# A change to a kernel

A Trainium2 kernel in Tile. Each change is traced through the code before it is run; then its result is given, and at the end why.

## The inputs

From the reference program:

~~~python
D_MODEL = 1024
BATCH = 1
SEQ = 512
DEPTH = 2
N_META = 16
CHUNK = 64
SUB = 16
RET_HEADS = 4
RET_DK = 128
RET_DV = 128
GLA_HEADS = 4
GLA_DK = 64
GLA_DV = 128
GLA_GATE_RANK = 16
GLA_TAU = 16.0
D_FF = 2816
CONV_W = 3
ROPE_BASE = 10000.0
EPS = 1e-6
RET_QK = RET_HEADS * RET_DK
RET_V = RET_HEADS * RET_DV
GLA_QK = GLA_HEADS * GLA_DK
GLA_V = GLA_HEADS * GLA_DV
D_MIX = RET_V + GLA_V
IN_SPLITS = (RET_QK, RET_QK, RET_V, RET_V, GLA_QK, GLA_QK, GLA_V, GLA_V, GLA_GATE_RANK)
IN_WIDTH = 2 * RET_QK + 2 * RET_V + 2 * GLA_QK + 2 * GLA_V + GLA_GATE_RANK
kernel_name = "hybrid_retention_gla_convffn"
_drawn_inputs = setup_inputs
def setup_inputs(seed: int = 0) -> dict:
    key = jax.random.key(seed)
    ks = jax.random.split(key, 18)
    nrm = lambda k, shape, s: jax.random.normal(k, shape, jnp.float32) * s
    gain = lambda k, shape: 1.0 + 0.02 * jax.random.normal(k, shape, jnp.float32)
    return {
        "x": nrm(ks[0], (BATCH, SEQ, D_MODEL), 1.0),
        "meta_tokens": nrm(ks[1], (N_META, D_MODEL), 1.0),
        "pre_mix_norm": gain(ks[2], (DEPTH, D_MODEL)),
        "w_in": nrm(ks[3], (DEPTH, D_MODEL, IN_WIDTH), D_MODEL ** -0.5),
        "gla_gate_w2": nrm(ks[4], (DEPTH, GLA_GATE_RANK, GLA_QK), GLA_GATE_RANK ** -0.5),
        "gla_gate_b": nrm(ks[5], (DEPTH, GLA_QK), 0.1),
        "ret_norm_w": gain(ks[6], (DEPTH, RET_V)),
        "gla_norm_w": gain(ks[7], (DEPTH, GLA_V)),
        "w_out": nrm(ks[8], (DEPTH, D_MIX, D_MODEL), D_MIX ** -0.5),
        "post_mix_norm": gain(ks[9], (DEPTH, D_MODEL)),
        "pre_ffn_norm": gain(ks[10], (DEPTH, D_MODEL)),
        "ffn_up": nrm(ks[11], (DEPTH, D_MODEL, 2 * D_FF), D_MODEL ** -0.5),
        "ffn_conv_w": nrm(ks[12], (DEPTH, CONV_W, 2 * D_FF), CONV_W ** -0.5),
        "ffn_conv_b": nrm(ks[13], (DEPTH, 2 * D_FF), 0.02),
        "ffn_down": nrm(ks[14], (DEPTH, D_FF, D_MODEL), D_FF ** -0.5),
        "post_ffn_norm": gain(ks[15], (DEPTH, D_MODEL)),
    }
def setup_inputs(seed=0):
    import zlib
    import numpy as np
    out = dict(_drawn_inputs(seed))
    spreads = {}
    factors = {'ret_norm_w': 2.885, 'gla_norm_w': 3.08, 'post_ffn_norm': 2.822}
    for name, (base, spread) in spreads.items():
        noise = np.random.default_rng([zlib.crc32(name.encode()), seed]).standard_normal(out[name].shape)
        drawn = base * np.exp(spread * noise) if base else spread * noise
        out[name] = __import__('jax').numpy.asarray(drawn.astype(out[name].dtype))
    for name, factor in factors.items():
        out[name] = (out[name] * factor).astype(out[name].dtype)
    return out
~~~

## The kernel

This version passes the check below.

~~~python
import math
from contextlib import ExitStack
import concourse.bass as bass
import concourse.tile as tile
from concourse import mybir
from concourse._compat import with_exitstack
F16 = mybir.dt.float16
F32 = mybir.dt.float32
U8 = mybir.dt.uint8
AF = mybir.ActivationFunctionType
ALU = mybir.AluOpType
P = 128
NMETA = 16
SEQ = 512
L = NMETA + SEQ
D = 1024
KD = D // P
DEPTH = 2
INW = 3600
DFF = 2816
KF = DFF // P
NH = 4
EPS = 1e-6
TAU = 16.0
ROPE_BASE = 10000.0
CHUNKS = [(0, 128), (128, 128), (256, 128), (384, 128), (512, 16)]
SPLIT = 256
LEVELS = [64, 32, 16, 8, 4, 2, 1]
WX = [400, 272, 144, 16]
SX = 8.0
SW = 128.0
SA = 8.0
IXW = 1.0 / (SX * SW)
IW = 1.0 / SW
IAW = 1.0 / (SA * SW)
C_RQ, C_RK, C_RV, C_RG, C_GQ, C_GK, C_GV, C_GR, C_GA = 0, 512, 1024, 1536, 2048, 2304, 2560, 3072, 3584
R_PRE, R_POST, R_PREF, R_POSTF, R_RET, R_GLA, R_GB = 0, 16, 32, 48, 64, 72, 80
NROW = 84
class Block:
    def __init__(self, kern, src, nk, cols, width, tag):
        self.kern, self.src, self.nk, self.cols, self.width = kern, src, nk, cols, width
        self.tag = tag
        self.done = False
    def fetch(self):
        if self.done:
            return
        self.done = True
        nc = self.kern.nc
        n = sum(w for _, w in self.cols)
        st = self.kern.stage.tile([P, self.nk * n], F32, tag="stage", name="st")
        stv = st.rearrange("p (k c) -> p k c", k=self.nk)
        off = 0
        for c0, w in self.cols:
            nc.sync.dma_start(stv[:, :, off : off + w], self.src[:, c0 : c0 + w].rearrange("(k p) c -> p k c", p=P))
            off += w
        self.units = []
        for o in range(0, n, self.width):
            w = min(self.width, n - o)
            u = self.kern.wpool.tile([P, 2, self.nk, w], F16, tag="unit", name="unit")
            s = stv[:, :, o : o + w]
            nc.scalar.activation(u[:, 0], s, AF.Copy, scale=SW)
            nc.vector.scalar_tensor_tensor(out=u[:, 1], in0=s, scalar=SW, in1=u[:, 0], op0=ALU.mult, op1=ALU.subtract)
            self.units.append(u)
class Kern:
    def __init__(self, ctx, tc, a):
        self.tc, self.nc, self.a = tc, tc.nc, a
        nc = self.nc
        pool = lambda name, bufs, **kw: ctx.enter_context(tc.tile_pool(name=name, bufs=bufs, **kw))
        self.const = pool("const", 1)
        self.stage = pool("stage", 2)
        self.wpool = pool("wpool", 12)
        self.gen = pool("gen", 42)
        self.small = pool("small", 4)
        self.pmm = pool("pmm", 3, space=bass.MemoryType.PSUM)
        self.pmx = pool("pmx", 5, space=bass.MemoryType.PSUM)
        self.bg = []
    def spawn(self, gen):
        self.bg.append(gen)
    def tick(self, n=1):
        for _ in range(n):
            while self.bg:
                gen = self.bg.pop(0)
                try:
                    next(gen)
                except StopIteration:
                    continue
                self.bg.append(gen)
                break
    def drain(self):
        while self.bg:
            self.tick()
    def g(self, shape, dt=F32, name="g"):
        return self.gen.tile(shape, dt, tag="g", name=name)
    def sm(self, shape, name, dt=F32, bufs=None):
        return self.small.tile(shape, dt, tag=name, name=name, **({"bufs": bufs} if bufs else {}))
    def mm(self, shape, name="mm"):
        return self.pmm.tile(shape, F32, tag="mm", name=name)
    def mx(self, shape, name="mx"):
        return self.pmx.tile(shape, F32, tag="mx", name=name)
    def constants(self):
        nc, a, c = self.nc, self.a, self.const
        self.ident = c.tile([P, P], F32, name="ident")
        nc.sync.dma_start(self.ident, a["c_ident"])
        rows = [self.g([P, P], F32, "rows") for i in range(5)]
        r0 = rows[0]
        for nm, off in (("pre_mix_norm", R_PRE), ("post_mix_norm", R_POST), ("pre_ffn_norm", R_PREF), ("post_ffn_norm", R_POSTF),
                        ("ret_norm_w", R_RET), ("gla_norm_w", R_GLA), ("gla_gate_b", R_GB)):
            n = 2 * a[nm].shape[1] // P
            nc.scalar.dma_start(r0[off : off + n, :], a[nm].rearrange("l (t p) -> (l t) p", p=P))
        nc.scalar.dma_start(rows[1][:88, :], a["ffn_conv_b"].rearrange("l (t p) -> (l t) p", p=P))
        cw = a["ffn_conv_w"].rearrange("l i (t p) -> (l i t) p", p=P)
        for i in range(3):
            nc.scalar.dma_start(rows[2 + i][:88, :], cw[88 * i : 88 * (i + 1), :])
        pt = self.mx([P, 512], "ptc")
        nc.tensor.transpose(pt[:, :NROW], r0[:NROW, :], self.ident[:NROW, :NROW])
        for i in range(4):
            nc.tensor.transpose(pt[:, 96 + 88 * i : 96 + 88 * (i + 1)], rows[1 + i][:88, :], self.ident[:88, :88])
        self.par = c.tile([P, NROW], F32, name="par")
        nc.vector.tensor_copy(self.par, pt[:, :NROW])
        self.cvec = c.tile([P, 4 * 88], F32, name="cvec")
        nc.vector.tensor_copy(self.cvec, pt[:, 96 : 96 + 352])
        self.pars = c.tile([P, 48], F32, name="pars")
        nc.vector.tensor_scalar(out=self.pars, in0=self.par[:, 0:48], scalar1=SX, scalar2=None, op0=ALU.mult)
        self.ones = c.tile([P, P], F32, name="ones")
        nc.gpsimd.memset(self.ones, 1.0)
        self.mhalf = c.tile([P, 8], F32, name="mhalf")
        nc.gpsimd.memset(self.mhalf, -0.5)
    def mixer_constants(self):
        nc, a, c = self.nc, self.a, self.const
        self.cosT = c.tile([P, L], F32, name="cosT")
        self.sinT = c.tile([P, L], F32, name="sinT")
        self.dtab = c.tile([P, NH, L], F32, name="dtab")
        self.mask = c.tile([P, len(LEVELS), 64], U8, name="mask")
        mf = self.g([P, len(LEVELS), 64], F32, "maskf")
        nc.sync.dma_start(mf, a["c_mask"].rearrange("p (l c) -> p l c", l=len(LEVELS)))
        nc.gpsimd.tensor_copy(out=self.mask, in_=mf)
        nc.sync.dma_start(self.cosT, a["c_cos"])
        nc.sync.dma_start(self.sinT, a["c_sin"])
        nc.sync.dma_start(self.dtab, a["c_decay"].rearrange("p (h t) -> p h t", h=NH))
    def rstd(self, ss, n, scale, eps, w=P):
        nc = self.nc
        t = self.sm([P, 8], "rs_t")
        r = self.sm([P, 8], "rs_r")
        nc.vector.tensor_scalar(out=t[:w, :n], in0=ss, scalar1=scale, scalar2=eps, op0=ALU.mult, op1=ALU.add)
        nc.gpsimd.tensor_tensor(out=r[:w, :n], in0=t[:w, :n], in1=self.mhalf[:w, :n], op=ALU.pow)
        return r
    def split(self, dst, src, n0, n1):
        self.nc.scalar.activation(dst[:, 0, n0:n1], src, AF.Copy)
        self.nc.vector.tensor_tensor(out=dst[:, 1, n0:n1], in0=src, in1=dst[:, 0, n0:n1], op=ALU.subtract)
    def token_rstd(self, acc, n0, n1):
        nc = self.nc
        n = n1 - n0
        nk = next(i for i in range(1, 9) if n % i == 0 and n // i <= P)
        w = n // nk
        st = self.mx([P, 8], "nst")
        for i in range(nk):
            nc.tensor.matmul(st[:w, i : i + 1], acc[:, i * w : (i + 1) * w], self.ones[:, :1], start=True, stop=True)
        r = self.rstd(st[:w, :nk], nk, 1.0 / D, EPS, w)
        bc = self.mx([P, 272], "nbc")
        for i in range(nk):
            dg = self.sm([P, P], "ndg")
            nc.vector.tensor_scalar(out=dg[:w, :w], in0=self.ident[:w, :w], scalar1=r[:w, i : i + 1], scalar2=None, op0=ALU.mult)
            nc.tensor.matmul(bc[:, i * w : (i + 1) * w], self.ones[:w, :], dg[:w, :w], start=True, stop=True)
        return bc
    def sumsq(self, acc, k, src, n, last):
        nc = self.nc
        if k == 0:
            nc.scalar.activation(acc[:, :n], src, AF.Square)
        else:
            sq = self.sm([P, 272], "sq", bufs=3)
            nc.scalar.activation(sq[:, :n], src, AF.Square)
            eng = nc.vector if last else nc.gpsimd
            eng.tensor_tensor(out=acc[:, :n], in0=acc[:, :n], in1=sq[:, :n], op=ALU.add)
    def post_norm(self, m, acc, n0, n1, rpost):
        nc = self.nc
        n = n1 - n0
        bc = self.token_rstd(acc, n0, n1)
        acc2 = self.sm([P, 272], "acc", bufs=4)
        for k in range(KD):
            t = self.sm([P, 272], "tmp")
            nc.vector.scalar_tensor_tensor(out=t[:, :n], in0=m[k][:, n0:n1], scalar=self.par[:, rpost + k : rpost + k + 1],
                                           in1=bc[:, :n], op0=ALU.mult, op1=ALU.mult)
            nc.gpsimd.tensor_tensor(out=self.h[:, k, n0:n1], in0=self.h[:, k, n0:n1], in1=t[:, :n], op=ALU.add)
            self.sumsq(acc2, k, self.h[:, k, n0:n1], n, True)
        return acc2
    def pre_norm(self, acc2, xh, n0, n1, rpre):
        nc = self.nc
        n = n1 - n0
        bc = self.token_rstd(acc2, n0, n1)
        for k in range(KD):
            t = self.sm([P, 272], "tmp")
            nc.vector.scalar_tensor_tensor(out=t[:, :n], in0=self.h[:, k, n0:n1], scalar=self.pars[:, rpre + k : rpre + k + 1],
                                           in1=bc[:, :n], op0=ALU.mult, op1=ALU.mult)
            self.split(xh[k], t[:, :n], n0, n1)
    def product(self, ps, units, rhs, n0, n1, m=P, first=True, last=True):
        nc = self.nc
        n = n1 - n0
        tot = len(units)
        for i, (u, k, x) in enumerate(zip(units, range(tot), rhs)):
            w, kk = u
            st, sp = first and i == 0, last and i == tot - 1
            nc.tensor.matmul(ps[:m, :n], w[:, 0, kk, :m], x[:, 0, n0:n1], start=st, stop=False)
            nc.tensor.matmul(ps[:m, :n], w[:, 0, kk, :m], x[:, 1, n0:n1], start=False, stop=False)
            nc.tensor.matmul(ps[:m, :n], w[:, 1, kk, :m], x[:, 0, n0:n1], start=False, stop=sp)
    def load_x(self):
        nc, a = self.nc, self.a
        self.xh = [self.g([P, 2, L], F16, "xh") for _ in range(KD)]
        self.h = self.const.tile([P, KD, L], F32, name="h")
        ss = self.const.tile([P, 8], F32, name="ss")
        nc.vector.memset(ss, 1.0)
        xs, ys = [], []
        for t, (c0, w) in enumerate(CHUNKS):
            xt = self.wpool.tile([P, D], F32, tag="unit", name="xt")
            if t == 0:
                nc.sync.dma_start(xt[:NMETA, :], a["meta_tokens"])
                nc.sync.dma_start(xt[NMETA:, :], a["x"][0, : P - NMETA, :])
            else:
                nc.sync.dma_start(xt[:w, :], a["x"][0, c0 - NMETA : c0 - NMETA + w, :])
            xs.append(xt)
        for t, (c0, w) in enumerate(CHUNKS):
            y = self.wpool.tile([P, D], F32, tag="unit", name="yt")
            nc.scalar.activation(y[:w], xs[t][:w], AF.Square, accum_out=ss[:w, t : t + 1])
            r = self.rstd(ss[:, t : t + 1], 1, 1.0 / D, EPS)
            nc.vector.tensor_scalar(out=y[:w], in0=xs[t][:w], scalar1=r[:w, 0:1], scalar2=None, op0=ALU.mult)
            ys.append(y)
        groups = [(0, 2, 0, 256), (2, 5, 256, 528)]
        for t0, t1, n0, n1 in groups:
            for k in range(KD):
                pt = self.mx([P, 272], "ptx")
                for t in range(t0, t1):
                    c0, w = CHUNKS[t]
                    nc.tensor.transpose(pt[:, c0 - n0 : c0 - n0 + w], ys[t][:w, k * P : (k + 1) * P], self.ident[:w, :w])
                n = n1 - n0
                nc.scalar.activation(self.xh[k][:, 0, n0:n1], pt[:, :n], AF.Copy, scale=self.pars[:, R_PRE + k : R_PRE + k + 1])
                nc.vector.scalar_tensor_tensor(out=self.xh[k][:, 1, n0:n1], in0=pt[:, :n], scalar=self.pars[:, R_PRE + k : R_PRE + k + 1],
                                               in1=self.xh[k][:, 0, n0:n1], op0=ALU.mult, op1=ALU.subtract)
        self.xs = xs
    def raw_h(self):
        nc = self.nc
        for t0, t1, n0, n1 in [(0, 2, 0, 256), (2, 5, 256, 528)]:
            for k in range(KD):
                if k % 4 == 0:
                    yield
                pt = self.mx([P, 272], "pth")
                for t in range(t0, t1):
                    c0, w = CHUNKS[t]
                    nc.tensor.transpose(pt[:, c0 - n0 : c0 - n0 + w], self.xs[t][:w, k * P : (k + 1) * P], self.ident[:w, :w])
                nc.scalar.activation(self.h[:, k, n0:n1], pt[:, : n1 - n0], AF.Copy)
    def plan(self):
        a = self.a
        self.blocks, self.key = [], {}
        def add(key, *args):
            self.key[key] = len(self.blocks)
            self.blocks.append(Block(self, *args))
        for l in range(DEPTH):
            w = a["w_in"][l]
            add((l, "ga"), w, KD, [(C_GA, 16)], 128, "u")
            for nm, c0, n in (("gk", C_GK, 1), ("gq", C_GQ, 1), ("gv", C_GV, 2)):
                for i in range(n):
                    add((l, nm, i), w, KD, [(c0 + 256 * i, 256)], 128, "u")
            two = lambda nm, c0, i: add((l, nm, i), w, KD, [(c0 + 256 * i, 256)], 128, "u")
            for nm, c0 in (("rk", C_RK), ("rq", C_RQ), ("rv", C_RV)):
                two(nm, c0, 0)
            two("gr", C_GR, 0)
            two("gr", C_GR, 1)
            two("rg", C_RG, 0)
            for nm, c0 in (("rk", C_RK), ("rq", C_RQ), ("rv", C_RV), ("rg", C_RG)):
                two(nm, c0, 1)
            for i in range(4):
                add((l, "out", i), a["w_out"][l], KD, [(256 * i, 256)], 128, "u")
            for i in range(KF // 2):
                add((l, "upa", i), a["ffn_up"][l], KD, [(256 * i, 256)], 128, "u")
                add((l, "upg", i), a["ffn_up"][l], KD, [(DFF + 256 * i, 256)], 128, "u")
            if l < DEPTH - 1:
                for i in range(4):
                    for kk, nk in ((0, 8), (8, 8), (16, 6)):
                        add((l, "dn", i, kk), a["ffn_down"][l][kk * P : (kk + nk) * P], nk, [(256 * i, 256)], 128, "u")
            else:
                for i in range(2):
                    for kk in range(0, KF, 2):
                        add((l, "dn", i, kk), a["ffn_down"][l][kk * P : (kk + 2) * P], 2, [(512 * i, 512)], 512, "u")
        self.ahead = 4
    def block(self, *key):
        i = self.key[key]
        for j in range(i, min(len(self.blocks), i + self.ahead)):
            self.blocks[j].fetch()
        return self.blocks[i].units
    def project(self, u, evac, half, m=P):
        n0, n1 = ((0, SPLIT), (SPLIT, L))[half]
        ps = self.mm([P, 272], "pj")
        self.product(ps, [(u, k) for k in range(KD)], self.xh, n0, n1, m=m)
        evac(ps[:m, : n1 - n0], n0, n1)
    def vt_evac(self, vt):
        return lambda ps, n0, n1: self.nc.scalar.activation(vt[:, n0:n1], ps, AF.Copy, scale=IXW)
    def v_natural(self, vt):
        nc = self.nc
        vn = self.g([P, 4, P], F32, "vn")
        vnt = self.sm([16, P], "vnt", bufs=6)
        pt = self.mx([P, 4, P], "ptv")
        pt2 = self.mx([P, P], "ptv2")
        for j in range(4):
            nc.tensor.transpose(pt[:, j, :], vt[:, j * P : (j + 1) * P], self.ident)
        nc.tensor.transpose(pt2[:16, :], vt[:, 512:528], self.ident)
        nc.scalar.activation(vn, pt, AF.Copy)
        nc.scalar.activation(vnt, pt2[:16, :], AF.Copy)
        return lambda j: vn[:, j, :] if j < 4 else vnt
    def head_out(self, blocks, vn, wcol, gate, merged, ret):
        nc = self.nc
        o = self.mx([P, 4, P], "o")
        o2 = self.mx([P, P], "o2")
        for i in range(5):
            wi = CHUNKS[i][1]
            dst = o[:, i, :] if i < 4 else o2[:wi, :]
            for j in range(i + 1):
                wj = CHUNKS[j][1]
                nc.tensor.matmul(dst, blocks(j, i)[:wj], vn(j), start=j == 0, stop=j == i)
        yield
        mv = self.sm([P, 5, 2], "mv")
        nc.gpsimd.memset(mv[:, 4, :], 1.0)
        for i in range(5):
            wi = CHUNKS[i][1]
            src = o[:, i, :] if i < 4 else o2[:wi, :]
            st = self.sm([P, 6], "bst", bufs=8)
            nc.vector.bn_stats(out=st[:wi], in_=src)
            nc.vector.bn_aggr(out=mv[:wi, i, :], in_=st[:wi])
        if ret:
            r = self.rstd(mv[:, :, 1], 5, 1.0, EPS)
        else:
            q = self.sm([P, 5], "ms")
            nc.vector.tensor_tensor(out=q, in0=mv[:, :, 0], in1=mv[:, :, 0], op=ALU.mult)
            nc.vector.tensor_tensor(out=q, in0=q, in1=mv[:, :, 1], op=ALU.add)
            r = self.rstd(q, 5, 1.0, EPS * 64.0)
        yield
        on = self.g([P, 4, P], F32, "on")
        ont = self.sm([16, P], "ont", bufs=2)
        onv = lambda i: on[:, i, :] if i < 4 else ont
        for i in range(5):
            wi = CHUNKS[i][1]
            src = o[:, i, :] if i < 4 else o2[:wi, :]
            if ret:
                nc.vector.tensor_scalar(out=onv(i), in0=src, scalar1=mv[:wi, i, 0:1], scalar2=r[:wi, i : i + 1],
                                        op0=ALU.subtract, op1=ALU.mult)
            else:
                nc.vector.tensor_scalar(out=onv(i), in0=src, scalar1=r[:wi, i : i + 1], scalar2=None, op0=ALU.mult)
        while gate[0] is None:
            yield
        for t0, t1, n0, n1 in [(0, 2, 0, SPLIT), (2, 5, SPLIT, L)]:
            yield
            pt = self.mx([P, 272], "pto")
            for t in range(t0, t1):
                c0, w = CHUNKS[t]
                nc.tensor.transpose(pt[:, c0 - n0 : c0 - n0 + w], onv(t), self.ident[:w, :w])
            t = self.sm([P, 272], "tmp")
            n = n1 - n0
            nc.vector.scalar_tensor_tensor(out=t[:, :n], in0=pt[:, :n], scalar=self.par[:, wcol : wcol + 1], in1=gate[0][:, n0:n1],
                                           op0=ALU.mult, op1=ALU.mult)
            self.split(merged, t[:, :n], n0, n1)
    def rope(self, ps, dst, n0, n1):
        nc = self.nc
        n = n1 - n0
        b = self.sm([P, 272], "tmp")
        nc.vector.tensor_tensor(out=dst[:, n0:n1], in0=ps, in1=self.cosT[:, n0:n1], op=ALU.mult)
        nc.vector.tensor_tensor(out=b[0:64, :n], in0=ps[64:128], in1=self.sinT[64:128, n0:n1], op=ALU.mult)
        nc.vector.tensor_tensor(out=b[64:128, :n], in0=ps[0:64], in1=self.sinT[0:64, n0:n1], op=ALU.mult)
        nc.gpsimd.tensor_tensor(out=dst[:, n0:n1], in0=dst[:, n0:n1], in1=b[:, :n], op=ALU.add)
    def ret_scores(self, hd, kT, qT, res):
        nc = self.nc
        pa, pb, pc = self.g([P, L], F32, "pa"), self.g([P, 400], F32, "pb"), self.g([P, 432], F32, "pc")
        tiles = [pa, pb, pc[:, 0:272], pc[:, 272:416], pc[:, 416:432]]
        for j in range(5):
            c0, w = CHUNKS[j]
            for n0 in range(c0, L, 272):
                n1 = min(L, n0 + 272)
                ps = self.mx([P, 272], "rs")
                nc.tensor.matmul(ps[:w, : n1 - n0], kT[:, c0 : c0 + w], qT[:, n0:n1], start=True, stop=True)
                nc.vector.tensor_tensor(out=tiles[j][:w, n0 - c0 : n1 - c0], in0=ps[:w, : n1 - n0], in1=self.dtab[:w, hd, n0 - c0 : n1 - c0], op=ALU.mult)
            yield
        res["sc"] = lambda j, i: tiles[j][:, CHUNKS[i][0] - CHUNKS[j][0] : CHUNKS[i][0] - CHUNKS[j][0] + CHUNKS[i][1]]
    def gla_decay(self, l, gaT, pr, res):
        nc = self.nc
        col = R_GB + 2 * l + pr
        bias = self.par[:, col : col + 1]
        nb = self.g([P, L], F32, "nl")
        e = self.g([P, L], F32, "ne")
        for n0, n1 in ((0, SPLIT), (SPLIT, L)):
            z = self.mx([P, 272], "z")
            zz = z[:, : n1 - n0]
            nc.tensor.matmul(zz, self.w2[:, pr * P : (pr + 1) * P], gaT[:, n0:n1], start=True, stop=True)
            nc.scalar.activation(e[:, n0:n1], zz, AF.Abs, bias=bias)
            nc.vector.tensor_scalar(out=nb[:, n0:n1], in0=zz, scalar1=bias, scalar2=0.0, op0=ALU.add, op1=ALU.min)
        yield
        nc.scalar.activation(e, e, AF.Exp, scale=-1.0)
        nc.scalar.activation(e, e, AF.Ln, bias=1.0)
        nc.vector.tensor_tensor(out=nb, in0=nb, in1=e, op=ALU.subtract)
        cum = res["cum"] = self.g([P, L], F32, "cum")
        for c0, w in CHUNKS:
            nc.vector.tensor_tensor_scan(out=cum[:, c0 : c0 + w], data0=self.ones[:, :w], data1=nb[:, c0 : c0 + w], initial=0.0,
                                         op0=ALU.mult, op1=ALU.add)
        yield
    def gla_scores(self, kT, qT, cum, res):
        nc = self.nc
        dg = [self.g([P, 4, P], F32, "dg") for _ in range(2)]
        dt = self.sm([16, 2, 16], "dgt", bufs=2)
        idb = self.ident[:, None, :].to_broadcast([P, 4, P])
        for h in range(2):
            hs = slice(64 * h, 64 * h + 64)
            ps = self.mx([P, 4, P], "d0")
            for c in range(4):
                nc.tensor.matmul(ps[:, c, :], kT[hs, c * P : (c + 1) * P], qT[hs, c * P : (c + 1) * P], start=True, stop=True)
            nc.vector.tensor_tensor(out=dg[h], in0=ps, in1=idb, op=ALU.mult)
            ptl = self.mx([P, 16], "ptl")
            nc.tensor.matmul(ptl[:16, :], kT[hs, 512:528], qT[hs, 512:528], start=True, stop=True)
            nc.vector.tensor_tensor(out=dt[:, h], in0=ptl[:16], in1=self.ident[:16, :16], op=ALU.mult)
        yield
        for li, lv in enumerate(LEVELS):
            n = L if lv <= 8 else 512
            nb = n // (2 * lv)
            v = lambda t: t.rearrange("p (b two l) -> p b two l", two=2, l=lv)
            arg = self.g([P, n], F32, "arg")
            cv, av = v(cum[:, :n]), v(arg)
            ref = cv[:, :, 0, lv - 1 : lv].to_broadcast([P, nb, lv])
            nc.vector.tensor_tensor(out=av[:, :, 0, :], in0=ref, in1=cv[:, :, 0, :], op=ALU.subtract)
            nc.vector.tensor_tensor(out=av[:, :, 1, :], in0=cv[:, :, 1, :], in1=ref, op=ALU.subtract)
            nc.scalar.activation(arg, arg, AF.Exp, scale=1.0 / TAU)
            nc.vector.tensor_tensor(out=av[:, :, 0, :], in0=av[:, :, 0, :], in1=v(kT[:, :n])[:, :, 0, :], op=ALU.mult)
            nc.gpsimd.tensor_tensor(out=av[:, :, 1, :], in0=av[:, :, 1, :], in1=v(qT[:, :n])[:, :, 1, :], op=ALU.mult)
            x = self.g([P, 2, n], F16, "lvx")
            self.split(x, arg, 0, n)
            for h in range(2):
                pb = self.mx([P, 512], "lps")
                ps, pst = pb[:, :256].rearrange("p (c t) -> p c t", c=4), pb[:16, 256:264]
                hs = slice(64 * h, 64 * h + 64)
                for c in range(5 if lv <= 8 else 4):
                    c0, w = CHUNKS[c]
                    keys = [x[hs, i, c0 : c0 + w] for i in range(2)]
                    qs = [v(x[hs, i, c0 : c0 + w])[:, :, 1, :] for i in range(2)]
                    dst = ps[:, c, :] if c < 4 else pst
                    nc.tensor.matmul(dst, keys[0], qs[0], start=True, stop=False)
                    nc.tensor.matmul(dst, keys[0], qs[1], start=False, stop=False)
                    nc.tensor.matmul(dst, keys[1], qs[0], start=False, stop=True)
                if lv == 64:
                    nc.vector.copy_predicated(dg[h][:, :, 64:128], self.mask[:, li, None, :].to_broadcast([P, 4, 64]), ps)
                else:
                    o4 = dg[h].rearrange("p c (b two l) -> p c b two l", two=2, l=lv)[:, :, :, 1, :]
                    m4 = self.mask[:, li, None, :].rearrange("p o (b l) -> p o b l", l=lv).to_broadcast([P, 4, 64 // lv, lv])
                    nc.vector.copy_predicated(o4, m4, ps.rearrange("p c (b l) -> p c b l", l=lv))
                if lv <= 8:
                    o4 = dt[:, h].rearrange("p (b two l) -> p b two l", two=2, l=lv)[:, :, 1, :]
                    m4 = self.mask[:16, li, :8].rearrange("p (b l) -> p b l", l=lv)
                    nc.vector.copy_predicated(o4, m4, pst.rearrange("p (b l) -> p b l", l=lv))
            yield
        ex = self.g([P, L], F32, "ex")
        nc.scalar.activation(ex, cum, AF.Exp, scale=1.0 / TAU)
        ek = self.g([P, 512], F32, "ek")
        c4 = cum[:, :512].rearrange("p (c s) -> p c s", c=4)
        nc.vector.tensor_tensor(out=ek.rearrange("p (c s) -> p c s", c=4), in0=c4[:, :, P - 1 : P].to_broadcast([P, 4, P]), in1=c4, op=ALU.subtract)
        nc.scalar.activation(ek, ek, AF.Exp, scale=1.0 / TAU)
        nc.gpsimd.tensor_tensor(out=ek, in0=ek, in1=kT[:, :512], op=ALU.mult)
        kx = self.g([P, 2, 512], F16, "kx")
        self.split(kx, ek, 0, 512)
        yield
        qa, qb = self.g([P, 400], F32, "qa"), self.g([P, 432], F32, "qb")
        qx = [qa, qb[:, 0:272], qb[:, 272:416], qb[:, 416:432]]
        for j in range(4):
            nq = min(P, WX[j])
            nc.vector.tensor_tensor(out=qx[j][:, :nq], in0=qT[:, P * (j + 1) : P * (j + 1) + nq], in1=ex[:, P * (j + 1) : P * (j + 1) + nq], op=ALU.mult)
        for j in (2, 1, 0):
            tot = ex[:, P * (j + 2) - 1 : P * (j + 2)]
            nc.vector.tensor_scalar(out=qx[j][:, P:], in0=qx[j + 1], scalar1=tot, scalar2=None, op0=ALU.mult)
        qha, qhb = self.g([P, 2, 400], F16, "qha"), self.g([P, 2, 432], F16, "qhb")
        self.split(qha, qa, 0, 400)
        self.split(qhb, qb, 0, 432)
        qh = [qha, qhb[:, :, 0:272], qhb[:, :, 272:416], qhb[:, :, 416:432]]
        yield
        xs = []
        for h in range(2):
            hs = slice(64 * h, 64 * h + 64)
            row = []
            for j in range(4):
                ps = self.mx([P, 400], "xps")
                wj = WX[j]
                k2 = [kx[hs, i, j * P : (j + 1) * P] for i in range(2)]
                q2 = [qh[j][hs, i, :] for i in range(2)]
                nc.tensor.matmul(ps[:, :wj], k2[0], q2[0], start=True, stop=False)
                nc.tensor.matmul(ps[:, :wj], k2[0], q2[1], start=False, stop=False)
                nc.tensor.matmul(ps[:, :wj], k2[1], q2[0], start=False, stop=True)
                if j < 2:
                    xt = self.g([P, 400 if j == 0 else 432], F32, "xsc")
                t = xt[:, :wj] if j < 2 else xt[:, 272:416] if j == 2 else xt[:, 416:432]
                nc.scalar.activation(t, ps[:, :wj], AF.Copy)
                row.append(t)
            xs.append(row)
            yield
        def blocks(h):
            def f(j, i):
                if i == j:
                    return dg[h][:, j, :] if j < 4 else dt[:, h, :]
                b = P * (i - j - 1)
                return xs[h][j][:, b : b + CHUNKS[i][1]]
            return f
        res["sc"] = [blocks(0), blocks(1)]
    def mixer(self, l):
        nc = self.nc
        self.merged = [self.g([P, 2, L], F16, "merged") for _ in range(KD)]
        self.w2 = self.g([16, 256], F32, "w2")
        nc.sync.dma_start(self.w2, self.a["gla_gate_w2"][l])
        out, vnat, gates = {}, {}, {("gr", h): [None] for h in range(4)} | {("rg", h): [None] for h in range(4)}
        tiles = [("ga", 0)]
        tiles += [(nm, h) for nm, n in (("gk", 2), ("gq", 2), ("gv", 4)) for h in range(n)]
        tiles += [(nm, h) for nm in ("rk", "rq", "rv") for h in range(2)]
        tiles += [("gr", h) for h in range(4)] + [("rg", 0), ("rg", 1)]
        tiles += [(nm, h) for nm in ("rk", "rq", "rv", "rg") for h in range(2, 4)]
        def evac(nm, h):
            def f(ps, n0, n1):
                if (nm, h) not in out:
                    out[nm, h] = self.g([16, L] if nm == "ga" else [P, L], F32, nm)
                t = out[nm, h]
                if nm in ("rk", "rq"):
                    self.rope(ps, t, n0, n1)
                else:
                    nc.scalar.activation(t[:, n0:n1], ps, AF.Silu if nm in gates_n else AF.Copy, scale=IXW)
            return f
        gates_n = ("gr", "rg")
        def gla(pr):
            res = {}
            yield from self.gla_decay(l, out["ga", 0], pr, res)
            yield from self.gla_scores(out["gk", pr], out["gq", pr], res["cum"], res)
            for h in range(2):
                hd = 2 * pr + h
                while ("gv", hd) not in vnat:
                    yield
                yield from self.head_out(res["sc"][h], vnat["gv", hd], R_GLA + 4 * l + hd, gates["gr", hd], self.merged[4 + hd], False)
        def ret(hd):
            res = {}
            yield from self.ret_scores(hd, out["rk", hd], out["rq", hd], res)
            while ("rv", hd) not in vnat:
                yield
            yield from self.head_out(res["sc"], vnat["rv", hd], R_RET + 4 * l + hd, gates["rg", hd], self.merged[hd], True)
        def vtr(key):
            vnat[key] = self.v_natural(out[key])
            yield
        def done(nm, h):
            if (nm, h) == ("gq", 1):
                self.spawn(gla(0))
                self.spawn(gla(1))
            elif nm in ("gv", "rv"):
                self.spawn(vtr((nm, h)))
            elif nm == "rq":
                self.spawn(ret(h))
            elif nm in gates_n:
                gates[nm, h][0] = out[nm, h]
        lead = 6
        seq = [(t, 0) for t in tiles[:lead]] + [(t, 1) for t in tiles[:lead]] + [(t, hf) for t in tiles[lead:] for hf in range(2)]
        for (nm, h), half in seq:
            u = self.block(l, *((nm,) if nm == "ga" else (nm, h // 2)))[h % 2 if nm != "ga" else 0]
            self.project(u, evac(nm, h), half, m=16 if nm == "ga" else P)
            if half:
                done(nm, h)
            self.tick()
        self.drain()
    def halves(self, l):
        return ((0 if l < DEPTH - 1 else 14, SPLIT), (SPLIT, L))
    def out_proj(self, l):
        nc = self.nc
        m = [self.g([P, L], F32, "m") for _ in range(KD)]
        xh = [self.g([P, 2, L], F16, "xh") for _ in range(KD)]
        order = [4, 5, 6, 7, 0, 1, 2, 3]
        for n0, n1 in self.halves(l):
            acc = self.sm([P, 272], "acc", bufs=4)
            for ct in range(KD):
                u = self.block(l, "out", ct // 2)[ct % 2]
                ps = self.mm([P, 272], "po")
                self.product(ps, [(u, k) for k in order], [self.merged[k] for k in order], n0, n1)
                nc.scalar.activation(m[ct][:, n0:n1], ps[:, : n1 - n0], AF.Copy, scale=IW)
                self.sumsq(acc, ct, m[ct][:, n0:n1], n1 - n0, ct == KD - 1)
            acc2 = self.post_norm(m, acc, n0, n1, R_POST + 8 * l)
            self.pre_norm(acc2, xh, n0, n1, R_PREF + 8 * l)
        self.xh = xh
    def ffn_up(self, l):
        nc = self.nc
        base = 0 if l < DEPTH - 1 else 14
        lo = 0 if l < DEPTH - 1 else NMETA
        av = []
        us = {}
        def conv(u, c, col):
            ci = lambda i: 88 + (l * 3 + i) * 44 + col
            nc.vector.tensor_scalar(out=c[:, lo:L], in0=u[:, 2 + lo : 2 + L], scalar1=self.cvec[:, ci(2) : ci(2) + 1],
                                    scalar2=self.cvec[:, l * 44 + col : l * 44 + col + 1], op0=ALU.mult, op1=ALU.add)
            for i in (1, 0):
                nc.vector.scalar_tensor_tensor(out=c[:, lo:L], in0=u[:, i + lo : i + L], scalar=self.cvec[:, ci(i) : ci(i) + 1],
                                               in1=c[:, lo:L], op0=ALU.mult, op1=ALU.add)
        def one(key, i, s, half):
            n0, n1 = self.halves(l)[half]
            unit = self.block(l, key, i)[s]
            if half == 0:
                u = self.g([P, 2 + L], F32, "u")
                if l < DEPTH - 1:
                    nc.gpsimd.memset(u[:, 0:2], 0.0)
                us[(key, i, s)] = u
            u = us[(key, i, s)]
            ps = self.mm([P, 272], "pu")
            self.product(ps, [(unit, k) for k in range(KD)], self.xh, n0, n1)
            nc.scalar.activation(u[:, 2 + n0 : 2 + n1], ps[:, : n1 - n0], AF.Copy, scale=IXW)
        def finish(i, s):
            col = 2 * i + s
            ca = self.g([P, L], F32, "ca")
            cg = self.g([P, L], F32, "cg")
            conv(us.pop(("upa", i, s)), ca, col)
            conv(us.pop(("upg", i, s)), cg, KF + col)
            nc.scalar.activation(ca[:, lo:], ca[:, lo:], AF.Gelu_apprx_tanh)
            nc.vector.scalar_tensor_tensor(out=cg[:, lo:], in0=ca[:, lo:], scalar=SA, in1=cg[:, lo:], op0=ALU.mult, op1=ALU.mult)
            t = self.g([P, 2, L], F16, "ffa")
            self.split(t, cg[:, lo:], lo, L)
            av.append(t)
        lead = 3
        pairs = [(i, x) for i in range(KF // 2) for x in range(2)]
        for half in range(2):
            for i, x in pairs[:lead]:
                one("upa", i, x, half)
                one("upg", i, x, half)
        for i, x in pairs[:lead]:
            finish(i, x)
        for i, x in pairs[lead:]:
            for half in range(2):
                one("upa", i, x, half)
                one("upg", i, x, half)
            finish(i, x)
        return av
    def ffn_down(self, l, av):
        nc = self.nc
        m = [self.g([P, L], F32, "m") for _ in range(KD)]
        xh = [self.g([P, 2, L], F16, "xh") for _ in range(KD)]
        accs = [self.sm([P, 272], "acc", bufs=4) for _ in range(2)]
        hv = ((0, SPLIT), (SPLIT, L))
        for g in range(2):
            for half, (n0, n1) in enumerate(hv):
                for ct in range(4 * g, 4 * g + 4):
                    ps = self.mm([P, 272], "pd")
                    units = []
                    for kk, nk in ((0, 8), (8, 8), (16, 6)):
                        u = self.block(l, "dn", ct // 2, kk)[ct % 2]
                        units += [(u, k) for k in range(nk)]
                    self.product(ps, units, av, n0, n1)
                    nc.scalar.activation(m[ct][:, n0:n1], ps[:, : n1 - n0], AF.Copy, scale=IAW)
                    self.sumsq(accs[half], ct, m[ct][:, n0:n1], n1 - n0, ct == KD - 1)
                if g == 1:
                    acc2 = self.post_norm(m, accs[half], n0, n1, R_POSTF + 8 * l)
                    self.pre_norm(acc2, xh, n0, n1, R_PRE + 8 * (l + 1))
        self.xh = xh
    def last_down(self, l, av):
        nc = self.nc
        gbc = [self.g([P, 512], F32, "gbc") for _ in range(2)]
        for i in range(2):
            nc.gpsimd.dma_start(gbc[i], self.a["post_ffn_norm"][l : l + 1, 512 * i : 512 * (i + 1)].to_broadcast([P, 512]))
        ys = [[self.g([P, 512], F32, "yo") for _ in range(2)] for _ in range(4)]
        ss = self.sm([P, 8], "sso", bufs=1)
        def part(i, toks):
            pss = [self.mm([P, 512], "pl") for _ in toks]
            for k in range(KF):
                u = self.block(l, "dn", i, k // 2 * 2)[0]
                for ps, t in zip(pss, toks):
                    c0 = NMETA + P * t
                    xa, xb = av[k][:, 0, c0 : c0 + P], av[k][:, 1, c0 : c0 + P]
                    nc.tensor.matmul(ps, xa, u[:, 0, k % 2, :], start=k == 0, stop=False)
                    nc.tensor.matmul(ps, xa, u[:, 1, k % 2, :], start=False, stop=False)
                    nc.tensor.matmul(ps, xb, u[:, 0, k % 2, :], start=False, stop=k == KF - 1)
            for ps, t in zip(pss, toks):
                nc.vector.tensor_scalar(out=ys[t][i], in0=ps, scalar1=IAW, scalar2=None, op0=ALU.mult)
                sq = self.g([P, 512], F32, "sqo")
                nc.scalar.activation(sq, ys[t][i], AF.Square, accum_out=ss[:, 2 * t + i : 2 * t + i + 1])
        def final(t):
            c0 = NMETA + P * t
            s = self.sm([P, 1], "sst")
            nc.vector.tensor_tensor(out=s, in0=ss[:, 2 * t : 2 * t + 1], in1=ss[:, 2 * t + 1 : 2 * t + 2], op=ALU.add)
            r = self.rstd(s, 1, 1.0 / D, EPS)
            for i in range(2):
                sl = slice(512 * i, 512 * (i + 1))
                hp = self.mx([P, 4, P], "hp")
                for k in range(4):
                    nc.tensor.transpose(hp[:, k, :], self.h[:, 4 * i + k, c0 : c0 + P], self.ident)
                y = ys[t][i]
                nc.vector.scalar_tensor_tensor(out=y, in0=y, scalar=r[:, 0:1], in1=gbc[i], op0=ALU.mult, op1=ALU.mult)
                nc.vector.tensor_tensor(out=y, in0=y, in1=hp.rearrange("p a b -> p (a b)"), op=ALU.add)
                nc.sync.dma_start(self.a["out"][0, P * t : P * (t + 1), sl], y)
        part(0, (0, 1, 2, 3))
        part(1, (0, 1))
        final(0)
        final(1)
        part(1, (2,))
        final(2)
        part(1, (3,))
        final(3)
    def run(self):
        self.plan()
        self.constants()
        self.load_x()
        self.mixer_constants()
        for l in range(DEPTH):
            if l == 0:
                self.spawn(self.raw_h())
            self.mixer(l)
            self.out_proj(l)
            av = self.ffn_up(l)
            if l < DEPTH - 1:
                self.ffn_down(l, av)
            else:
                self.last_down(l, av)
@with_exitstack
def hybrid_trunk(ctx: ExitStack, tc: tile.TileContext, a):
    Kern(ctx, tc, a).run()
_INS = ["x", "meta_tokens", "pre_mix_norm", "w_in", "gla_gate_w2", "gla_gate_b", "ret_norm_w", "gla_norm_w", "w_out",
        "post_mix_norm", "pre_ffn_norm", "ffn_up", "ffn_conv_w", "ffn_conv_b", "ffn_down", "post_ffn_norm"]
def _constants():
    import numpy as np
    c = {"c_ident": np.eye(P, dtype=np.float32)}
    half = 64
    inv = (ROPE_BASE ** (-(np.arange(half, dtype=np.float32) / np.float32(half)).astype(np.float64))).astype(np.float32)
    ang = (inv[:, None] * np.arange(L, dtype=np.float32)[None, :]).astype(np.float64)
    cos, sin = np.cos(ang) * IXW, np.sin(ang) * IXW
    c["c_cos"] = np.concatenate([cos, cos]).astype(np.float32)
    c["c_sin"] = np.concatenate([sin, -sin]).astype(np.float32)
    diff = np.arange(L)[None, :] - np.arange(P)[:, None]
    dec = np.zeros((P, NH, L))
    for h in range(NH):
        dec[:, h, :] = np.where(diff >= 0, np.exp(np.log(1.0 - 2.0 ** (-5.0 - h)) * np.maximum(diff, 0)), 0.0) * 128 ** -0.5
    c["c_decay"] = dec.reshape(P, NH * L).astype(np.float32)
    s = np.arange(P)[:, None]
    masks = []
    for lv in LEVELS:
        b = np.arange(64)[None, :] // lv
        masks.append((s // (2 * lv) == b) & (s % (2 * lv) < lv))
    c["c_mask"] = np.concatenate(masks, axis=1).astype(np.float32)
    return c
def kernel(**inputs):
    import numpy as np
    import concourse.bacc as bacc
    from concourse.bass_utils import run_bass_kernel_spmd
    nc = bacc.Bacc("TRN2", target_bir_lowering=False, num_devices=1)
    arrays, a = {}, {}
    src = {n: np.ascontiguousarray(inputs[n]) for n in _INS}
    src.update(_constants())
    for n, v in src.items():
        arrays[f"in_{n}"] = v
        a[n] = nc.dram_tensor(f"in_{n}", v.shape, mybir.dt.from_np(v.dtype), kind="ExternalInput").ap()
    a["out"] = nc.dram_tensor("out_0", (1, SEQ, D), F32, kind="ExternalOutput").ap()
    with tile.TileContext(nc) as tc:
        hybrid_trunk(tc, a)
    r = run_bass_kernel_spmd(nc, [arrays], core_ids=[0])
    return r.results[0]["out_0"]
~~~

## The check

Each version is built for the chip and then run in the instruction-level simulator with its race detector on. The run must end, and the outputs must be finite and agree with the reference within bounds. A version can fail by a data race, a semaphore race, a deadlock, NaN or inf, wrong values, a read of memory that it has not written, or a refusal by the build. The simulator fills memory that was never written with NaN and refuses most reads of bytes that still belong to an earlier tile. Tile gives a tile its slot at its first write; tiles of one tag take their slots in the order in which the code first writes them, while other ready work may be reordered; a deadlock over slots is found when the kernel is built.

## Change 1, to the kernel above

~~~diff
--- before.py
+++ after.py
@@ -69,7 +69,7 @@
         self.const = pool("const", 1)
         self.stage = pool("stage", 2)
         self.wpool = pool("wpool", 12)
-        self.gen = pool("gen", 42)
+        self.gen = pool("gen", 40)
         self.small = pool("small", 4)
         self.pmm = pool("pmm", 3, space=bass.MemoryType.PSUM)
         self.pmx = pool("pmx", 5, space=bass.MemoryType.PSUM)
@@ -78,14 +78,14 @@
         self.bg.append(gen)
     def tick(self, n=1):
         for _ in range(n):
-            while self.bg:
-                gen = self.bg.pop(0)
+            i = 0
+            while i < len(self.bg):
                 try:
-                    next(gen)
+                    if next(self.bg[i]) is None:
+                        break
+                    i += 1
                 except StopIteration:
-                    continue
-                self.bg.append(gen)
-                break
+                    self.bg.pop(i)
     def drain(self):
         while self.bg:
             self.tick()
@@ -259,12 +259,11 @@
                 for i in range(n):
                     add((l, nm, i), w, KD, [(c0 + 256 * i, 256)], 128, "u")
             two = lambda nm, c0, i: add((l, nm, i), w, KD, [(c0 + 256 * i, 256)], 128, "u")
-            for nm, c0 in (("rk", C_RK), ("rq", C_RQ), ("rv", C_RV)):
+            for i in range(2):
+                for nm, c0 in (("rk", C_RK), ("rq", C_RQ), ("rv", C_RV)):
+                    two(nm, c0, i)
+            for nm, c0 in (("gr", C_GR), ("rg", C_RG)):
                 two(nm, c0, 0)
-            two("gr", C_GR, 0)
-            two("gr", C_GR, 1)
-            two("rg", C_RG, 0)
-            for nm, c0 in (("rk", C_RK), ("rq", C_RQ), ("rv", C_RV), ("rg", C_RG)):
                 two(nm, c0, 1)
             for i in range(4):
                 add((l, "out", i), a["w_out"][l], KD, [(256 * i, 256)], 128, "u")
@@ -304,7 +303,7 @@
         nc.scalar.activation(vn, pt, AF.Copy)
         nc.scalar.activation(vnt, pt2[:16, :], AF.Copy)
         return lambda j: vn[:, j, :] if j < 4 else vnt
-    def head_out(self, blocks, vn, wcol, gate, merged, ret):
+    def head_out(self, blocks, vn, wcol, gate, slot, ret):
         nc = self.nc
         o = self.mx([P, 4, P], "o")
         o2 = self.mx([P, P], "o2")
@@ -332,7 +331,7 @@
             r = self.rstd(q, 5, 1.0, EPS * 64.0)
         yield
         on = self.g([P, 4, P], F32, "on")
-        ont = self.sm([16, P], "ont", bufs=2)
+        ont = self.sm([16, P], "ont", bufs=8)
         onv = lambda i: on[:, i, :] if i < 4 else ont
         for i in range(5):
             wi = CHUNKS[i][1]
@@ -343,7 +342,8 @@
             else:
                 nc.vector.tensor_scalar(out=onv(i), in0=src, scalar1=r[:wi, i : i + 1], scalar2=None, op0=ALU.mult)
         while gate[0] is None:
-            yield
+            yield "waits"
+        merged = self.merged[slot] = self.g([P, 2, L], F16, "merged")
         for t0, t1, n0, n1 in [(0, 2, 0, SPLIT), (2, 5, SPLIT, L)]:
             yield
             pt = self.mx([P, 272], "pto")
@@ -501,15 +501,14 @@
         res["sc"] = [blocks(0), blocks(1)]
     def mixer(self, l):
         nc = self.nc
-        self.merged = [self.g([P, 2, L], F16, "merged") for _ in range(KD)]
+        self.merged = [None] * KD
         self.w2 = self.g([16, 256], F32, "w2")
         nc.sync.dma_start(self.w2, self.a["gla_gate_w2"][l])
         out, vnat, gates = {}, {}, {("gr", h): [None] for h in range(4)} | {("rg", h): [None] for h in range(4)}
         tiles = [("ga", 0)]
         tiles += [(nm, h) for nm, n in (("gk", 2), ("gq", 2), ("gv", 4)) for h in range(n)]
-        tiles += [(nm, h) for nm in ("rk", "rq", "rv") for h in range(2)]
-        tiles += [("gr", h) for h in range(4)] + [("rg", 0), ("rg", 1)]
-        tiles += [(nm, h) for nm in ("rk", "rq", "rv", "rg") for h in range(2, 4)]
+        tiles += [(nm, 2 * i + j) for i in range(2) for nm in ("rk", "rq", "rv") for j in range(2)]
+        tiles += [(nm, h) for nm in ("gr", "rg") for h in range(4)]
         def evac(nm, h):
             def f(ps, n0, n1):
                 if (nm, h) not in out:
@@ -528,14 +527,14 @@
             for h in range(2):
                 hd = 2 * pr + h
                 while ("gv", hd) not in vnat:
-                    yield
-                yield from self.head_out(res["sc"][h], vnat["gv", hd], R_GLA + 4 * l + hd, gates["gr", hd], self.merged[4 + hd], False)
+                    yield "waits"
+                yield from self.head_out(res["sc"][h], vnat["gv", hd], R_GLA + 4 * l + hd, gates["gr", hd], 4 + hd, False)
         def ret(hd):
             res = {}
             yield from self.ret_scores(hd, out["rk", hd], out["rq", hd], res)
             while ("rv", hd) not in vnat:
-                yield
-            yield from self.head_out(res["sc"], vnat["rv", hd], R_RET + 4 * l + hd, gates["rg", hd], self.merged[hd], True)
+                yield "waits"
+            yield from self.head_out(res["sc"], vnat["rv", hd], R_RET + 4 * l + hd, gates["rg", hd], hd, True)
         def vtr(key):
             vnat[key] = self.v_natural(out[key])
             yield
@@ -544,7 +543,7 @@
                 self.spawn(gla(0))
                 self.spawn(gla(1))
             elif nm in ("gv", "rv"):
-                self.spawn(vtr((nm, h)))
+                self.bg.insert(0, vtr((nm, h)))
             elif nm == "rq":
                 self.spawn(ret(h))
             elif nm in gates_n:
~~~

### Trace

1. Hunks in order.
- `gen` goes from 42 to 40 slots of tag "g", 2144 B each.
- `tick` changes from round robin to front-first; a generator that yields a value is skipped.
- `plan` reorders the w_in blocks: rk, rq, rv for i=0, then for i=1, then gr 0,1 and rg 0,1.
- `head_out` takes `slot`, raises "ont" to 8 buffers, and creates its merged tile after the gate.
- `mixer` starts `self.merged` as `[None] * KD` and reorders `tiles`.
- The wait loops yield "waits"; `vtr` is inserted at the front of `bg`.

2. Does `tick` keep every generator alive? A None yield breaks, "waits" moves `i` on, and StopIteration pops index `i`. `yield from` passes the value through. `drain` loops while `bg` is non-empty, and by then every gate is set and every `vtr` has run, so some generator advances on each tick. The Python terminates.

3. Block order against use order. `tiles` uses ga, gk, gq, gv0, gv1, rk0, rq0, rv0, rk1, rq1, rv1, gr0, gr1, rg0, rg1, counted as blocks of two heads. `plan` adds the same sequence. `block` finds units by key, so columns cannot be mixed up.

4. Merged tiles: `merged = self.merged[slot] = ...` precedes both `self.split(merged, ...)` calls, which cover 0–256 and 256–528. Slots are `4 + hd` and `hd`, eight in all. `out_proj` reads `self.merged[k]` after `self.drain()`. Every byte read has a writer.

5. Generator timeline, one tick per projection half. Tick 11 (gq1 half 1) runs gla0's first part. gv0–gv3 `vtr` parts run at ticks 12, 14, 16 and 18. gla0's 17 parts reach the gate at tick 33, with rv0 and rv1 `vtr` at 28 and 30. From there gla1 advances. rv2 and rv3 `vtr` run at 40 and 42; gr0's gate opens at 44. gla0 writes its first merged tile at 45–46 and starts head 1's matmuls at 46.

6. Do 40 "g" slots hold?
- Tick 27: xh 8, w2, ga, gk1, gq1, four gv `vn`, rk/rq four, rv0, dg 2, kx, qha, qhb, xsc 2. That is 28.
- Tick 43: xh 8, gk1, gq1, `vn` gv1–3 and rv0–3 (7), rk/rq 8, dg[1], xsc 2, on, cum, gla1's dg 2, gr0, plus arg and lvx. That is 35.
- Tick 54: xh 8, rk/rq 8, `vn` rv 4 and gv 2, gr2, gr3, merged 2, rg0, rg1, dg 2, kx, qha, qhb, xsc 4. That is 37, the highest found in the mixer.
- After rg3 xh goes, and each ret adds only pa, pb, pc, on and merged.

Step 7 continues with the other phases.

7. `out_proj` holds merged 8, m 8, xh 8: 24. `ffn_up` ends near av 21, xh 8, u 2, ca, cg, ffa: 34. `ffn_down` holds av 22, m 8 and the new xh 8: 38. `last_down` holds at most av 22, gbc 2, ys 8, sqo: 33. All are at most 40, so the smaller pool fits in code order.

8. PSUM tag "mx", five slots. `o` and `o2` live only until `onv` is written, which is before `yield "waits"`. The wait for `vnat` stands before `o` is written. So a parked generator holds no mx tile. A `vtr` that cuts in between adds ptv and ptv2: four.

9. Tag "vnt", still `bufs=6`. After tick 30 six are live: gv0–3, rv0, rv1. gla0's head 0 matmuls at tick 31 release gv0's. rv2 at tick 40 makes six again. rv3 at tick 42 is a seventh: gv1, gv2, gv3, rv0, rv1, rv2 are all still to be read in code order. Does the write `nc.scalar.activation(vnt, pt2[:16, :], AF.Copy)` close a cycle?

10. The first release is gv1's, by head 1's `nc.tensor.matmul(dst, blocks(j, i)[:wj], vn(j), ...)` at tick 46. Its inputs dg[1], dt, xs[1] and vnt of gv1 were written before tick 42. It needs two mx slots, after lps, pto and earlier tiles in order. The blocked copy pins ptv2 only, leaving four; lps needs one at a time, and pto plus `o` and `o2` fit. pto needs on (written) and gr0, whose "g" slot follows rv3's `vn`, a copy that stands before the blocked one. No later vnt write lies on the path: all eight precede. So nothing on the route to the release waits for rv3's vnt, and the copy can go last.

11. Is stepping past a blocked first write already needed elsewhere? In "unit" (12 slots) the passing order fetches through rq0 when gv0's first half is projected: 1 + 2·6 = 13 units, the 13th ahead in code of ga's second-half read. That path needs the same reordering and builds, and the diff leaves this prefix of blocks as it was. The vnt shortage is therefore a stall rather than a cycle.

12. Tag "ont", eight buffers: at most eight heads per layer, so waiting on gates cannot exhaust it. "dgt" holds two, one per gla. Per-partition space: −2·2144 B for gen, +6·512 B for ont, a net fall.

13. Operands and engines are unchanged in every moved instruction. Cross-engine order through tiles comes from tracked accesses, and no manual wait was removed.

14. Weighing: no wrong index, no unwritten read, and "g" stays at or below 38. The riskiest access is rv3's vnt write as seventh into six slots; it closes because head 1's matmul for gv1 depends on nothing behind it. The forecast is a pass, with a slot deadlock at build as the remaining risk.

Verdict before the run: it passes the check (chance of passing: 80 in 100).

### Result

The version passed the check.

## Why change 1 passed

A near version deadlocked:

~~~text
DeadlockException: Deadlock detected!
Tile mv_3287 (needed by I-3288, InstMemset from kernel.py::318) is waiting for a slot of tag 'mv' (without tag= or offset=, a tile's tag is its name) of pool 'small' (bufs=4); all of that tag's slots are held by mv_2985, mv_3046, mv_3220, mv_3266.
[cut]
~~~

From that version to this one:

~~~diff
--- before.py
+++ after.py
@@ -79,12 +79,12 @@
     def tick(self, n=1):
         for _ in range(n):
-            while self.bg:
-                gen = self.bg.pop(0)
+            i = 0
+            while i < len(self.bg):
                 try:
-                    next(gen)
+                    if next(self.bg[i]) is None:
+                        break
+                    i += 1
                 except StopIteration:
-                    continue
-                self.bg.append(gen)
-                break
+                    self.bg.pop(i)
     def drain(self):
         while self.bg:
@@ -343,5 +343,5 @@
                 nc.vector.tensor_scalar(out=onv(i), in0=src, scalar1=r[:wi, i : i + 1], scalar2=None, op0=ALU.mult)
         while gate[0] is None:
-            yield
+            yield "waits"
         merged = self.merged[slot] = self.g([P, 2, L], F16, "merged")
         for t0, t1, n0, n1 in [(0, 2, 0, SPLIT), (2, 5, SPLIT, L)]:
@@ -528,5 +528,5 @@
                 hd = 2 * pr + h
                 while ("gv", hd) not in vnat:
-                    yield
+                    yield "waits"
                 yield from self.head_out(res["sc"][h], vnat["gv", hd], R_GLA + 4 * l + hd, gates["gr", hd], 4 + hd, False)
         def ret(hd):
@@ -534,5 +534,5 @@
             yield from self.ret_scores(hd, out["rk", hd], out["rq", hd], res)
             while ("rv", hd) not in vnat:
-                yield
+                yield "waits"
             yield from self.head_out(res["sc"], vnat["rv", hd], R_RET + 4 * l + hd, gates["rg", hd], hd, True)
         def vtr(key):
@@ -544,5 +544,5 @@
                 self.spawn(gla(1))
             elif nm in ("gv", "rv"):
-                self.spawn(vtr((nm, h)))
+                self.bg.insert(0, vtr((nm, h)))
             elif nm == "rq":
                 self.spawn(ret(h))
~~~

The weak point is a head's working set: `o`, `o2` and `r`, and in a retention head `mv` too, stay open across the bare `yield` between the statistics and the `onv` writes; a GLA head reads its `mv` last for `q`, before that `yield`. Tag "mv" has 4 slots, and a mixer has six head generators.

`if next(self.bg[i]) is None: break` keeps it right. The front generator is resumed on the next tick until it returns "waits", so the next part of the same head normally follows. Both kinds of `yield "waits"` stand where no `mv` is open: before `head_out`, or after the `onv` writes. Counted by ticks, gla0 reaches its gate at 33, resumes at 44 and ends at 50. gla1 runs parts 1 to 9 in the gap, all before its `mv`, and opens one only at 56. The rets start in the drain, when all gates are set. So in code order one `mv` is open at a time.

The near version took the front generator, ran one part and appended it. Its message shows a fifth `mv` memset waiting while four are held, as interleaved heads would give. The rest of the cycle is not printed; likely the five "mx" slots, two per open head, close it.

The starting kernel has that `tick` too. Likely its tile order protected it: rq 2 and 3, which spawn the last rets, came after gr and rg 0, 1. The slot rule comes from the message and the stated Tile rules.

On a chip. No chip run of this version is shown, and a pass in the simulator leaves that open.

The trace in hindsight. The forecast was right. Step 8 decided it, with step 2's reading of `tick`: a parked generator holds no mx tile, and the same lines cover `mv`. The trace never counted "mv", the tag on which the near version stopped, so its named riskiest access was not the nearest danger.

The totals of steps 6 and 7, 28, 35, 37, 24, 34, 38 and 33, all recount.

The pass settles the doubt of steps 9 to 11: six "vnt" slots for a seventh tile in code order still build. Step 10's route round it rested on Tile reordering ready work.

To carry over. When a change alters how generators that share pool tags are interleaved, count for each tag with few slots how many tiles are open across every yield, and check that a generator which is set aside holds none of them, or that the tag has slots for all the tiles that can be open at once, or that nothing on the route to the release waits for the blocked write.
